# Forward pass of two adaptively normalised transformer blocks with mixed attention layers

A Trainium2 kernel in Tile, and a series of changes to it. Each change is traced through the code, then its result is given.

Weights stream from HBM in the order of ITEMS: load() fetches them, process() consumes them by index, and split() turns a weight into a high and a low F32R part, so that mm3 can form a product from three TensorE matmuls. Modulation items go through ada(), which accumulates on VectorE and leaves a fin in pend; the fin sums over partitions with a matmul and stores into col0, ada_col or grow. Attention runs through pipeline(), which emits the stages P, S, M, N, T and V of successive units and spreads a list of fill steps between them. SBUF tiles share slots by tag, PSUM has four slots of tag A and two each of B and C, and a tile takes its slot at its first write. Semaphores are derived from the tile accesses, so what the code has to get right is the order in which it emits writes, reads and slot reuse.

## The inputs

The reference program's inputs, by name, type and shape:

~~~text
x: float32 [1, 512, 1024]
c: float32 [1, 1024]
rel_bias: float32 [32, 8]
norm_g: float32 [2, 1024]
ada_w: float32 [2, 1024, 3072]
ada_b: float32 [2, 3072]
attn_w_in: float32 [1, 1024, 3336]
attn_sinks: float32 [1, 8]
attn_b_f: float32 [1, 8]
attn_w_out: float32 [1, 1024, 1024]
lru_w_in: float32 [1, 1024, 2048]
lru_conv_w: float32 [1, 4, 1024]
lru_conv_b: float32 [1, 1024]
lru_w_a: float32 [1, 8, 128, 128]
lru_b_a: float32 [1, 1024]
lru_w_x: float32 [1, 8, 128, 128]
lru_b_x: float32 [1, 1024]
lru_lambda: float32 [1, 1024]
lru_w_out: float32 [1, 1024, 1024]
final_g: float32 [1024]
c_2: float32 [1, 1024]
rel_bias_2: float32 [32, 16]
ada_w_2: float32 [2, 1024, 6144]
ada_b_2: float32 [2, 6144]
ln_g_2: float32 [2, 2, 1024]
ln_b_2: float32 [2, 2, 1024]
ev_w_in_2: float32 [1, 1024, 2528]
ev_w_out_2: float32 [1, 1024, 1024]
nsa_pe_k_2: float32 [1, 32, 64]
nsa_pe_v_2: float32 [1, 32, 64]
nsa_w1_k_2: float32 [1, 2048, 256]
nsa_w2_k_2: float32 [1, 256, 64]
nsa_w1_v_2: float32 [1, 2048, 256]
nsa_w2_v_2: float32 [1, 256, 64]
dsa_kv_norm_2: float32 [1, 128]
dsa_w_uk_2: float32 [1, 128, 8, 64]
dsa_w_uv_2: float32 [1, 128, 8, 64]
od_w_in_2: float32 [1, 1024, 3072]
od_w_out_2: float32 [1, 1024, 1024]
diff_lam_2: float32 [1, 4, 64]
diff_subln_2: float32 [1, 128]
mlp_w1_2: float32 [2, 1024, 4096]
mlp_w2_2: float32 [2, 4096, 1024]
~~~

## The kernel

This version passes the check below. Parts that the changes do not touch are left out, as marked.

~~~python
import math
from contextlib import ExitStack
import numpy as np
import concourse.bass as bass
import concourse.tile as tile
from concourse import mybir
from concourse._compat import with_exitstack
F32 = mybir.dt.float32
F32R = mybir.dt.float32r
AF = mybir.ActivationFunctionType
OP = mybir.AluOpType
AX = mybir.AxisListType
PSUM = bass.MemoryType.PSUM
DRAM = bass.MemoryType.DRAM
D = 1024
S = 512
KC = D // 128
NB = S // 128
BIG = 1e30
GONE = -3e38
ALPHA = 4.0 ** 0.25
LAMBDA_INIT = 0.8 - 0.6 * math.exp(-0.3)
BL = 640
NCMP = 31
TOPK = 128
MLP_CHUNKS = (8, 8, 8, 4, 4)
RAW_W = 1040
def _t(a, n=128):
    return ((a, a + n),)
def _pair(base, j):
    return _t(base + j * 64, 64) + _t(base + (j + 4) * 64, 64)
# ... lines 32 to 39 left out
def _ada_src(s):
    return (f"ada_w/{s}", 0) if s < 2 else (f"ada_w_2/{(s - 2) // 2}", 3 * D * (s % 2))
def _ada_cols(s):
    src, b = _ada_src(s)
    return [("c", src, _t(b + j * 128) + _t(b + D + j * 128), (s, j, k)) for j in range(KC) for k in range(2)]
def _ada_row(s):
    src, b = _ada_src(s)
    return [("r", src, _t(b + 2 * D + q * 256, 256), (s, q, k)) for q in range(4) for k in range(2)]
def _w(src, *tiles):
    return [("w", src, t, None) for t in tiles]
def _cols(src, start, n):
    return _w(src, *[_t(start + 128 * i) for i in range(n)])
def _tm(src, *groups):
    return [("t", src, g, k) for g in groups for k in range(2)]
def _out(src, k0, c, scale=None):
    return [("o", src, (k0 + g, half), scale) for half in range(2) for g in range(0, c, 2)]
def _mlp(l, s):
    items, k = [], 0
    for n, c in enumerate(MLP_CHUNKS):
        last = n == len(MLP_CHUNKS) - 1
        items += _cols(f"mlp_w1_2/{l}", 128 * k, c) + _out(f"mlp_w2_2/{l}", k, c, s if last else None)
        k += c
    return items
# ... lines 63 to 94 left out
def _width(it):
    kind, src, p, extra = it
    if kind == "o":
        return 2 * 512
    if kind == "n":
        return p[1] * extra
    return {"w": KC, "k": 1}.get(kind, KC // 2) * sum(b - a for a, b in p)
ITEMS = _items()
VECS = [("c", 8), ("c2", 8), ("ng", 16), ("adab", 6 * 16), ("cw", 32), ("cb", 8), ("ba", 8), ("bx", 8), ("lam", 8),
        ("fg", 8), ("lng", 32), ("lnb", 32), ("sub", 1), ("pek", 16), ("pev", 16), ("w2k", 128), ("w2v", 128)]
ROWS = [("fg", 1024), ("lng", 4096), ("lnb", 4096), ("gate", 6144), ("sink", 8), ("bf", 8), ("kvn", 128), ("lam", 256)]
CSTS = [("ident", 128), ("ones", 128), ("tri", 128), ("cmask", 128), ("cm", 128)]
def _offsets(spec):
    d, o = {}, 0
    for n, w in spec:
        d[n] = (o, w)
        o += w
    return d, o
VOFF, NV = _offsets(VECS)
ROFF, NR = _offsets(ROWS)
COFF, NCST = _offsets(CSTS)
def _bucket(n):
    n = np.maximum(n, 0)
    nf = np.maximum(n, 1).astype(np.float32)
    large = 16 + (np.log(nf / np.float32(16)) / np.float32(math.log(8.0)) * np.float32(16)).astype(np.int32)
    return np.where(n < 16, n, np.minimum(large, 31))
# ... lines 121 to 123 left out
    def put(n, a):
        o, w = COFF[n]
        c[:, o:o + w] = a.reshape(128, w)
# ... lines 127 to 143 left out
def _arrays(i):
    def mat(src):
        name, l = src.split("/")
        return i[name][int(l)]
# ... lines 148 to 170 left out
    def col(v):
        return v.reshape(-1, 128).T
# ... lines 173 to 177 left out
    def pe(a):
        return a[0].reshape(16, 2, 64).transpose(1, 2, 0).reshape(128, 16)
    vec = {"c": col(i["c"][0]), "c2": col(i["c_2"][0]), "ng": col(i["norm_g"].reshape(-1)), "adab": np.concatenate(ab, 1),
# ... lines 181 to 185 left out
           "w2v": i["nsa_w2_v_2"][0].reshape(2, 128, 64).transpose(1, 0, 2).reshape(128, 128)}
    row = {"fg": i["final_g"], "lng": i["ln_g_2"], "lnb": i["ln_b_2"], "gate": np.concatenate(gate), "sink": i["attn_sinks"][0],
           "bf": i["attn_b_f"][0], "kvn": i["dsa_kv_norm_2"][0], "lam": i["diff_lam_2"][0]}
    cst, oh = _constants()
    return {
        "x": i["x"][0].reshape(NB, 128, D).transpose(1, 0, 2).reshape(128, NB * D),
        "wts": w,
        "vec": np.concatenate([vec[n] for n, _ in VECS], axis=1),
        "row": np.concatenate([row[n].reshape(-1) for n, _ in ROWS])[None, :],
        "tab": np.concatenate([i["rel_bias"], i["rel_bias_2"]], axis=1),
        "lruw": np.stack([i["lru_w_a"][0], i["lru_w_x"][0]]).transpose(2, 0, 1, 3).reshape(128, 2048),
        "cst": cst,
        "oh": oh,
    }
@with_exitstack
def tile_two_blocks(ctx: ExitStack, tc: tile.TileContext, A: dict, out: bass.AP, dbg=None):
    nc = tc.nc
    V, ACT, G, PE = nc.vector, nc.scalar, nc.gpsimd, nc.tensor
    ctx.enter_context(tc.manual_schedule())
    sb = ctx.enter_context(tc.tile_pool(name="sb", bufs=1))
    pp = ctx.enter_context(tc.tile_pool(name="pp", bufs=1, space=PSUM))
    dr = ctx.enter_context(tc.tile_pool(name="dr", bufs=1, space=DRAM))
    count = [0]
    def tl(shape, tag, bufs=1, dt=F32):
        count[0] += 1
        return sb.tile(shape, dt, tag=tag, bufs=bufs, name=f"{tag}_{count[0]}")
    NPS = {"A": 4, "B": 2, "C": 2}
    def pt_(tag):
        count[0] += 1
        return pp.tile([128, 512], F32, tag=tag, bufs=NPS[tag], name=f"ps{tag}_{count[0]}")
    def buf(k, dt=F32):
        return tl([128, KC, S], f"P{k}", 1, dt)
    def new_h(k):
        return buf(k, F32R), buf(k + 1, F32R)
    def show(name, ap):
        if dbg is not None and name in dbg:
            nc.sync.dma_start(dbg[name], ap)
    vec = tl([128, NV], "vec")
    G.dma_start(vec, A["vec"])
    x = tl([128, NB, D], "x")
    for tb in range(NB):
        G.dma_start(x[:, tb, :], A["x"][:, tb * D:(tb + 1) * D])
    cst = tl([128, NCST], "cst")
    G.dma_start(cst, A["cst"])
    def vc(name, a=0, n=None):
        o, w = VOFF[name]
        return vec[:, o + a:o + (w if n is None else a + n)]
    def cc(name):
        o, w = COFF[name]
        return cst[:, o:o + w]
    def row_ap(name, a, n, parts=128):
        o, w = ROFF[name]
        r = A["row"]
        return bass.AP(tensor=r.tensor, offset=r.offset + o + a, ap=[[0, parts], [1, n]])
    ident, ones, tri, cmask, cm = (cc(n) for n in ("ident", "ones", "tri", "cmask", "cm"))
    srow = tl([128, 8 + 8 + 128], "srow")
    G.dma_start(srow, row_ap("sink", 0, 144))
    sink, bfrow, kvn = srow[:, 0:8], srow[:, 8:16], srow[:, 16:144]
    half_neg = tl([128, 1], "expo")
    V.memset(half_neg, -0.5)
    mneg = tl([128, 1], "mneg")
    V.memset(mneg, -1.0 / D)
    def small(n, tag="sm", bufs=8):
        return tl([128, n], f"{tag}{n}", bufs)
    def rsqrt(o, v):
        n = v.shape[-1]
        G.tensor_tensor(o, v, half_neg.to_broadcast([128, n]) if n > 1 else half_neg, OP.pow)
    cact = tl([128, 16], "cact")
    cth = small(16)
    ACT.activation(cth, vc("c", 0, 16), AF.Tanh, scale=0.5)
    V.scalar_tensor_tensor(cact, cth, 1.0, vc("c", 0, 16), OP.add, OP.mult)
    V.tensor_scalar(cact, cact, 0.5, None, OP.mult)
    NRAW, NHI, LOOK = 3, 4, 2
    woff = [0]
    for it in ITEMS:
        woff.append(woff[-1] + _width(it))
    is_w = [it[0] in "wtok" for it in ITEMS]
    word, n = [], 0
    for f in is_w:
        word.append(n)
        n += f
    st = {"loaded": 0, "proc": 0, "acc": None, "adaps": "C"}
    raw, hl = {}, {}
    ready, released, done = [], set(), [False] * len(ITEMS)
    ada_col, grow, pend = {}, {}, []
    def load():
        while st["loaded"] < len(ITEMS) and (st["loaded"] < NRAW or done[st["loaded"] - NRAW]):
            i = st["loaded"]
            w = _width(ITEMS[i])
            raw[i] = tl([128, RAW_W], "wraw", NRAW)
            nc.sync.dma_start(raw[i][:, :w], A["wts"][:, woff[i]:woff[i] + w])
            st["loaded"] = i + 1
    def split(i):
        w = _width(ITEMS[i])
        kind, src, p, s = ITEMS[i]
        if kind == "o" and s is not None:
            flush()
            f = slice(p[1] * 512, p[1] * 512 + 512)
            v = raw[i][:, :w].rearrange("p (k n) -> p k n", k=2)
            G.tensor_tensor(v, v, grow[s][:, None, f].to_broadcast([128, 2, 512]), OP.mult)
        h, l = tl([128, RAW_W], "whi", NHI, F32R), tl([128, RAW_W], "wlo", NHI, F32R)
        ACT.copy(h[:, :w], raw[i][:, :w])
        V.tensor_tensor(l[:, :w], raw[i][:, :w], h.bitcast(F32)[:, :w], OP.subtract)
        hl[i] = h, l
    def flush():
        while pend:
            pend.pop(0)()
    def ada(i):
        kind, src, p, (s, j, kh) = ITEMS[i]
        c0 = (0 if s < 2 else 8) + 4 * kh
        r = raw[i][:, :4 * 256].rearrange("p (k n) -> p k n", k=4)
        if kh == 0:
            while len(pend) >= 1:
                pend.pop(0)()
            st["acc"] = tl([128, 256], "adacc", 2)
        acc = st["acc"]
        for k in range(4):
            if k + kh == 0:
                V.tensor_scalar(acc, r[:, k, :], cact[:, c0:c0 + 1], None, OP.mult)
            else:
                V.scalar_tensor_tensor(acc, r[:, k, :], cact[:, c0 + k:c0 + k + 1], acc, OP.mult, OP.add)
        if kh == 0:
            return
        if kind == "c":
            if s > 0 and j == 0:
                ada_col[s] = tl([128, 2, 8], "adac", 4)
            def fin():
                ps = pt_(st["adaps"])
                for q in range(2):
                    PE.matmul(ps[:, q:q + 1], acc[:, q * 128:q * 128 + 128], ones[:, 0:1], start=True, stop=True)
                if s == 0:
                    first_cols(j, ps)
                else:
                    V.tensor_copy(ada_col[s][:, :, j], ps[:, 0:2])
        else:
            if j == 0:
                grow[s] = tl([128, D], "grow")
                G.dma_start(grow[s], row_ap("gate", s * D, D))
            def fin():
                ps = pt_(st["adaps"])
                PE.matmul(ps[:, :256], ones, acc, start=True, stop=True)
                g = grow[s][:, j * 256:j * 256 + 256]
                V.scalar_tensor_tensor(g, ps[:, :256], 0.0 if s < 2 else 1.0, g, OP.add, OP.add)
        pend.append(fin)
    class Weight:
        def __init__(self, i):
            self.i = i
            w = _width(ITEMS[i])
            if is_w[i]:
                k = {"w": KC, "t": 4, "o": 2, "k": 6}[ITEMS[i][0]]
                self.h, self.l = (t[:, :w].rearrange("p (k n) -> p k n", k=k) for t in hl[i])
            else:
                self.h = raw[i][:, :w].rearrange("p (k n) -> p k n", k=ITEMS[i][2][1])
    def can(i):
        return not is_w[i] or word[i] < NHI or word[i] - NHI in released
    def process():
        i = st["proc"]
        load()
        assert st["loaded"] > i and can(i), (i, ITEMS[i])
        if ITEMS[i][0] in "cr":
            ada(i)
            done[i] = True
        else:
            if is_w[i]:
                split(i)
                done[i] = True
            ready.append(i)
        st["proc"] = i + 1
        load()
    def ahead():
        while st["proc"] < len(ITEMS) and len(ready) < LOOK and st["loaded"] > st["proc"] and can(st["proc"]):
            process()
    def get():
        flush()
        while not ready:
            process()
        w = Weight(ready.pop(0))
        ahead()
        return w
    def rel(w):
        if is_w[w.i]:
            released.add(word[w.i])
        else:
            done[w.i] = True
            load()
        ahead()
    def mm3(ps, lh, ll, rh, rl, start, stop):
        PE.matmul(ps, lh, rh, start=start, stop=False)
        PE.matmul(ps, lh, rl, start=False, stop=False)
        PE.matmul(ps, ll, rh, start=False, stop=stop)
    def fm_k(ps, w, h, k, t0=0, n=S):
        mm3(ps[:, t0:t0 + n], w.h[:, k, :], w.l[:, k, :], h[0][:, k, t0:t0 + n], h[1][:, k, t0:t0 + n], k == 0, k == KC - 1)
    def tm_half(ps, w, n, h, tb, kh):
        t = slice(tb * 128, tb * 128 + 128)
        for k in range(4):
            mm3(ps[:, :n], h[0][:, 4 * kh + k, t], h[1][:, 4 * kh + k, t], w.h[:, k, :n], w.l[:, k, :n],
                k + kh == 0, k + kh == 4)
    late, defer = [], []
    def run_late():
        while late:
            late.pop(0)()
    def run_deferred(n=None):
        for _ in range(len(defer) if n is None else n):
            defer.pop(0)()
    def fm_steps(h, ev):
        box = {}
        def a():
            n = len(defer)
            box["w"], box["ps"] = get(), pt_("A")
            for k in range(4):
                fm_k(box["ps"], box["w"], h, k)
            run_deferred(n)
        def b():
            for k in range(4, KC):
                fm_k(box["ps"], box["w"], h, k)
            rel(box["w"])
            late.append(lambda: ev(box["ps"]))
        return [a, b]
    def tm_steps(h, n, ev):
# ... lines 405 to 418 left out
        return [step(tb) for tb in range(NB)]
    def run(steps):
        for f in steps:
            f()
            run_late()
    def fm_group(h, evacs):
        for ev in evacs:
            run(fm_steps(h, ev))
    def copy_to(dst, scale=None):
        def ev(ps):
            if scale is None:
                ACT.copy(dst, ps)
            else:
                ACT.mul(dst, ps, scale)
        return ev
    def rms(src, dst, eps):
        ss, v, rs = small(1), small(1), small(1)
        ACT.activation(dst, src, AF.Square, accum_out=ss)
        V.tensor_scalar(v, ss, 1.0 / D, eps, OP.mult, OP.add)
        rsqrt(rs, v)
        V.tensor_scalar(dst, src, rs, None, OP.mult)
# ... lines 440 to 447 left out
    def to_h(half, n, sc, bc, h):
        for b in range(4):
# ... lines 450 to 454 left out
            for q in range(2):
# ... lines 456 to 463 left out
                V.tensor_tensor(h[1][:, c, t], f[:, :256], h[0].bitcast(F32)[:, c, t], OP.subtract)
    def split_to(h, c, f):
        ACT.copy(h[0][:, c, :], f)
        V.tensor_tensor(h[1][:, c, :], f, h[0].bitcast(F32)[:, c, :], OP.subtract)
# ... lines 468 to 482 left out
    def opening(s, n, h, g, b, pieces):
        box = {}
        def a():
            flush()
            box["m"] = mod_cols(s, g, b)
            to_h(0, n, *box["m"], h)
        def rest():
            ws, pss = {}, {}
            for half in range(2):
                if half:
                    to_h(1, n, *box["m"], h)
                i = 0
                while i < len(pieces):
                    if pieces[i][0] == "tm":
                        n_, e = pieces[i][1]
                        if half == 0:
                            ws[i] = [get(), get()]
                        for tb in (2 * half, 2 * half + 1):
                            ps = pt_("A")
                            for kh in range(2):
                                tm_half(ps, ws[i][kh], n_, h, tb, kh)
                                if tb == NB - 1:
                                    rel(ws[i][kh])
                            e(tb, ps)
                        i += 1
                        continue
                    js = [j for j in (i, i + 1) if j < len(pieces) and pieces[j][0] == "fm"]
                    if half == 0:
                        for j in js:
                            ws[j], pss[j] = get(), pt_("A")
                    for k in range(KC):
                        for j in js:
                            fm_k(pss[j], ws[j], h, k, half * 256, 256)
                    if half:
                        for j in js:
                            rel(ws[j])
                            pieces[j][1](pss[j])
                    i += len(js)
        return a, rest
    def accumulate(s, tb, f, ps, alpha):
        t = tl([128, 512], "h32", 3)
        V.tensor_tensor(t, ps, grow[s][:, f], OP.mult)
        if alpha is None:
            V.tensor_tensor(x[:, tb, f], x[:, tb, f], t, OP.add)
        else:
            V.scalar_tensor_tensor(x[:, tb, f], x[:, tb, f], alpha, t, OP.mult, OP.add)
    def out_steps(s, y, k0, alpha):
        box = {}
        def step(half, tb):
            f, t = slice(half * 512, half * 512 + 512), slice(tb * 128, tb * 128 + 128)
            def go():
                if tb == 0:
                    box[half] = [get(), get()]
                ps = pt_("A")
                for k in range(4):
                    w = box[half][k // 2]
                    mm3(ps, y[0][:, k0 + k, t], y[1][:, k0 + k, t], w.h[:, k % 2, :], w.l[:, k % 2, :], k == 0, k == 3)
                    if tb == NB - 1 and k % 2:
                        rel(w)
                late.append(lambda: accumulate(s, tb, f, ps, alpha))
            return go
        return [step(half, tb) for half in range(2) for tb in range(NB)]
    def out_chunk(s, y, c, alpha):
        for half in range(2):
            pss = [pt_("A") for _ in range(NB)]
            for g in range(0, c, 2):
                w = get()
                for tb in range(NB):
                    t = slice(tb * 128, tb * 128 + 128)
                    for k in range(2):
                        mm3(pss[tb], y[0][:, g + k, t], y[1][:, g + k, t], w.h[:, k, :], w.l[:, k, :], g + k == 0, g + k == c - 1)
                rel(w)
            for tb in range(NB):
                accumulate(s, tb, slice(half * 512, half * 512 + 512), pss[tb], alpha)
    def out_last(y, k0, fin, mid=None):
        ws = [get() for _ in range(4)]
        for tb in range(NB):
            t = slice(tb * 128, tb * 128 + 128)
            sums = small(2)
            for half in range(2):
                f = slice(half * 512, half * 512 + 512)
                ps = pt_("A")
                for k in range(4):
                    w = ws[2 * half + k // 2]
                    mm3(ps, y[0][:, k0 + k, t], y[1][:, k0 + k, t], w.h[:, k % 2, :], w.l[:, k % 2, :], k == 0, k == 3)
                    if tb == NB - 1 and k % 2:
                        rel(w)
                V.tensor_tensor_reduce(x[:, tb, f], ps, x[:, tb, f], scale=1.0, scalar=0.0, op0=OP.add, op1=OP.add,
                                       accum_out=sums[:, half:half + 1])
                if tb == NB - 1 and half == 0 and mid is not None:
                    mid()
            fin(tb, sums)
    def row(name, k):
        t = tl([128, D], "bias", 2)
        G.dma_start(t, row_ap(name, k * D, D))
        return t
    def affine(g, b):
        for tb in range(NB):
            G.tensor_tensor(x[:, tb, :], x[:, tb, :], g, OP.mult)
            if b is not None:
                G.tensor_tensor(x[:, tb, :], x[:, tb, :], b, OP.add)
    tab = tl([33, 24], "tab")
    V.memset(tab, 1.0)
    G.dma_start(tab[0:32, :], A["tab"])
    ohb = tl([128, KC, S], "P2").rearrange("p a b -> p (a b)")
    oh, bsb = ohb[0:33, 0:2 * BL], ohb[0:16, 2 * BL:4 * BL]
    G.dma_start(oh, A["oh"])
    for k, (c0, n) in enumerate(((8, 16), (0, 8))):
        for a in range(0, BL, 512):
            w = min(512, BL - a)
            ps = pt_("C")
            PE.matmul(ps[:n, :w], tab[:, c0:c0 + n], oh[:, k * BL + a:k * BL + a + w], start=True, stop=True)
            ACT.copy(bsb[:n, k * BL + a:k * BL + a + w], ps[:n, :w])
    brow = dr.tile([24, BL], F32, name="brow")
    G.dma_start(brow[0:8, :], bsb[:8, BL:])
    G.dma_start(brow[8:24, :], bsb[:16, :BL])
    brep = dr.tile([24, 128, BL], F32, name="brep")
    r0 = brow[0:1, :]
    def replicate(h0, n):
        G.dma_start(brep[h0:h0 + n], bass.AP(tensor=r0.tensor, offset=r0.offset + h0 * BL, ap=[[BL, n], [0, 128], [1, BL]]))
    def bias_pair(ha, hb, n=512):
        t = tl([128, 2, 512], "bias", 2)
        for k, h in enumerate((ha, hb)):
            b = brep[h]
            G.dma_start(t[:, k, :n], bass.AP(tensor=b.tensor, offset=b.offset + 127, ap=[[BL - 1, 128], [1, n]]))
        return t
    def pipeline(units, fill=(), need=None):
        fill, n = list(fill), len(units)
        total, taken = len(fill), 0
        def pop(upto):
            nonlocal taken
            while taken < min(upto, total):
                fill[taken]()
                taken += 1
        if units:
            units[0]["P"]()
        for i in range(n + 3):
            if i < n:
                units[i]["S"]()
            if 0 <= i - 2 < n:
                units[i - 2]["N"]()
            if i < n:
                units[i]["M"]()
            if i + 1 < n:
                units[i + 1]["P"]()
            pop(total * (2 * i + 1) // (2 * n + 4))
            if 0 <= i - 2 < n:
                units[i - 2]["T"]()
            run_late()
            pop(total * (2 * i + 2) // (2 * n + 4))
            if 0 <= i - 3 < n:
                units[i - 3]["V"]()
            run_late()
        while taken < total:
            pop(taken + 1)
            run_late()
    def qk(ps, q, k):
        PE.matmul(ps, q, k, start=True, stop=True)
    def softmax_front(segs, z, ps, m, l):
        for i, g in enumerate(segs):
# ... lines 643 to 648 left out
    def transposes(z, b, lo, hi_, dst, eng):
        ps = pt_("B")
        for c in range(lo, hi_, 128):
            PE.transpose(ps[:, c:c + 128], z[:, b, c:c + 128], ident)
        (ACT.copy if eng else V.tensor_copy)(dst[:, b, lo:hi_], ps[:, lo:hi_])
    def unit(segs, pv_blocks, coef=None, before=None, sums=None, finish=None):
        u = {}
        nseg = len(segs)
        def p_():
            u["z"] = tl([128, 2, 512], "z", 4)
            before(u["z"], segs)
        def s_():
            u["ps"] = [pt_("A"), pt_("A")]
            for g in segs:
                qk(u["ps"][g["b"]][:, g["o"]:g["o"] + g["n"]], g["q"], g["k"])
        def m_():
            u["m"], u["l"] = small(nseg, "sg"), small(nseg, "sg")
            softmax_front(segs, u["z"], u["ps"], u["m"], u["l"])
            if sums is not None:
                sums(segs, u["m"], u["l"])
# ... lines 669 to 676 left out
        def t_():
            u["pt"] = tl([128, 2, 512], "pt", 2)
            for b in range(2):
                gs = [g for g in segs if g["b"] == b]
                transposes(u["z"], b, min(g["o"] for g in gs), max(g["o"] + g["n"] for g in gs), u["pt"], True)
        def v_():
            for b, c, v, o, start, stop in pv_blocks:
                PE.matmul(o(), v, u["pt"][:, b, c:c + 128], start=start, stop=stop)
            if finish is not None:
                finish()
        u.update(P=p_, S=s_, M=m_, N=n_, T=t_, V=v_)
        return u
    def halves(b):
        return slice(64 * b, 64 * b + 64)
    QGROUPS = ((3,), (2, 0), (1,))
    def dense_unit(qbs, q, k, v, before, pvo, coef=None, first=True, last=True, finish=None):
        segs, blocks = [], []
        for b in range(2):
            o = 0
            for qb in qbs:
                n = (qb + 1) * 128
                segs.append(dict(b=b, o=o, n=n, q=q[halves(b), qb * 128:qb * 128 + 128], k=k[halves(b), 0:n], qb=qb))
                o += n
        for g in segs[:len(qbs)]:
            for kb in range(g["qb"] + 1):
                for b in range(2):
                    blocks.append((b, g["o"] + kb * 128, v(b, kb), pvo(b, g["qb"]), first and kb == 0, last and kb == g["qb"]))
        return unit(segs, blocks, coef, before, None, finish)
    pvs = {}
    def pv_out(j, b, qb):
        def o():
            if j not in pvs:
                pvs[j] = pt_("C")
            return pvs[j][halves(b), qb * 128:qb * 128 + 128]
        return o
    def causal_bias(ha, hb):
        bt = {}
        def before(z, segs):
            if not bt:
                bt[0] = bias_pair(ha, hb)
            for g in segs:
                g["bias"] = bt[0][:, g["b"], 512 - g["n"]:512]
        return before
    load()
    nst = tl([128, NB, D], "acc")
    for tb in range(NB):
        rms(x[:, tb, :], nst[:, tb, :], 1e-6)
    replicate(0, 8)
    nsink = tl([128, 8], "nsink")
    V.tensor_scalar(nsink, sink, -1.0, None, OP.mult)
    col0, one_b = tl([128, 2, 8], "modc", 2), tl([128, 8], "adab1")
    o0 = VOFF["adab"][0]
    V.tensor_scalar(one_b, vec[:, o0 + 8:o0 + 16], 1.0, None, OP.add)
    def first_cols(j, ps):
        V.tensor_tensor(col0[:, 0, j:j + 1], ps[:, 0:1], vec[:, o0 + j:o0 + j + 1], OP.add)
        V.scalar_tensor_tensor(col0[:, 1, j:j + 1], ps[:, 1:2], one_b[:, j:j + 1], vc("ng", j, 1), OP.add, OP.mult)
    h = new_h(0)
    fa, fb = buf(2), buf(3)
    ee = tl([128, 6, S], "e")
    aq, bq = fa[:, 0:4, :], fa[:, 4:8, :]
    ak, bk, av = fb[:, 0, :], fb[:, 1:5, :], fb[:, 5, :].rearrange("p (a b) -> p a b", a=NB)
    gates = [ee[:, c, :] for c in range(6)] + [fb[:, 6, :], fb[:, 7, :]]
    first_ps = [pt_("A") for _ in range(4)] + [pt_("C") for _ in range(2)]
    st["adaps"] = "B"
    def first_h(j):
        ps = pt_("B")
        for tb in range(NB):
            PE.transpose(ps[:, tb * 128:tb * 128 + 128], nst[:, tb, j * 128:j * 128 + 128], ident)
        f = tl([128, 512], "h32", 3)
        ACT.activation(f, ps, AF.Identity, bias=col0[:, 0, j:j + 1], scale=col0[:, 1, j:j + 1])
        split_to(h, j, f)
    held = None
    for j in range(KC + 1):
        w = None
        if j < KC:
            while not ready:
                process()
            flush()
            first_h(j)
            w = get()
        if held is not None:
            for t in range(6):
                k = j - 1
                mm3(first_ps[t], held.h[:, t, :], held.l[:, t, :], h[0][:, k, :], h[1][:, k, :], k == 0, k == KC - 1)
            rel(held)
        held = w
    st["adaps"] = "C"
    for j in range(4):
        ACT.mul(aq[:, j, :], first_ps[j], -0.125)
    ac = tl([128, NB, D], "acc")
    bv = ac[:, 0:2, :].rearrange("p a b -> p (a b)").rearrange("p (t c) -> p t c", t=NB)
    avT = ac[:, 2, 0:512]
    V.tensor_copy(ak, first_ps[4])
    V.tensor_copy(avT, first_ps[5])
    def av_transpose():
        ps = pt_("B")
        for tb in range(NB):
            PE.transpose(ps[:, tb * 128:tb * 128 + 128], avT[:, tb * 128:tb * 128 + 128], ident)
        V.tensor_copy(av, ps.rearrange("p (a b) -> p a b", a=NB))
    defer.append(av_transpose)
    ftok = tl([128, NB, 8], "ftok")
    def ev_f(tb, ps):
        V.tensor_tensor(ftok[:, tb, :], ps[:, 0:8], bfrow, OP.add)
        ACT.copy(bv[:, tb, 0:252], ps[:, 8:260])
    def softplus_neg(o, v, n):
        t1, t2, t3, t4 = (small(n, "spl", 4) for _ in range(4))
        V.tensor_scalar(t1, v, -1.0, None, OP.mult)
        V.tensor_tensor(t2, t1, v, OP.min)
        ACT.activation(t2, t2, AF.Exp)
        V.tensor_scalar(t3, t2, 2.0, None, OP.add)
        V.reciprocal(t3, t3)
        V.tensor_tensor(t2, t2, t3, OP.mult)
        V.tensor_tensor(t3, t2, t2, OP.mult)
        V.tensor_scalar(t4, t3, 2.0 / 19, 2.0 / 17, OP.mult, OP.add)
        for d in (15, 13, 11, 9, 7, 5, 3, 1):
            V.tensor_tensor(t4, t4, t3, OP.mult)
            V.tensor_scalar(t4, t4, 2.0 / d, None, OP.add)
        V.tensor_tensor(t2, t2, t4, OP.mult)
        V.scalar_tensor_tensor(o, t1, 0.0, t2, OP.max, OP.add)
    nlogf, nftot = tl([128, NB, 8], "nlogf"), tl([128, NB, 8], "nftot")
    frow = dr.tile([8, S], F32, name="frow")
    def forget_sums():
        softplus_neg(nlogf.rearrange("p a b -> p (a b)"), ftok.rearrange("p a b -> p (a b)"), 32)
        def sums():
            ps = pt_("B")
            for tb in range(NB):
                for t2 in range(tb + 1):
                    PE.matmul(ps[:, tb * 8:tb * 8 + 8], tri if t2 == tb else ones, nlogf[:, t2, :], start=t2 == 0, stop=t2 == tb)
            V.tensor_copy(nftot, ps[:, 0:32].rearrange("p (a b) -> p a b", a=NB))
            def rows():
                ps = pt_("B")
                for tb in range(NB):
                    PE.transpose(ps[0:8, tb * 128:tb * 128 + 128], nftot[:, tb, :], ident)
                fs = tl([8, S], "h32", 3)
                V.tensor_scalar(fs, ps[0:8, :], -1.0, None, OP.mult)
                G.dma_start(frow, fs)
            defer.append(rows)
        defer.append(sums)
    def silu_to(dst):
        def ev(ps):
            th = tl([128, 512], "h32", 3)
            ACT.activation(th, ps, AF.Tanh, scale=0.5)
            V.scalar_tensor_tensor(dst, th, 1.0, ps, OP.add, OP.mult)
        return ev
    def stage(j):
        def fin():
            ACT.copy(fa[:, j, :], pvs[j])
        return fin
    units = []
    for j in range(4):
        bt = {}
        def before(z, segs, j=j, bt=bt):
            if not bt:
                bt[0] = bias_pair(j, j + 4, 256)
            for g in segs:
                g["bias"] = bt[0][:, g["b"], 256 - g["n"]:256]
                g["init"] = nsink[:, j + 4 * g["b"]:j + 4 * g["b"] + 1]
        def sums(segs, m, l, j=j):
            es = small(4, "sg")
            for b in range(2):
                ACT.activation(es[:, 2 * b:2 * b + 2], m[:, 2 * b:2 * b + 2], AF.Exp, bias=sink[:, j + 4 * b:j + 4 * b + 1], scale=1.0)
            V.tensor_tensor(l, l, es, OP.add)
# ... lines 839 to 883 left out
        def f():
            if not y:
                y.extend(new_h(0))
            t = tl([128, 512], "h32", 3)
            V.scalar_tensor_tensor(t, fa[:, c, :], 0.5, gates[c], OP.mult, OP.mult)
            split_to(y, c, t)
# ... lines 890 to 910 left out
    L = {}
    def lru_front(c):
        def ev(ps):
# ... lines 914 to 923 left out
            for j in range(3):
                V.scalar_tensor_tensor(xc, xp[:, j:j + 512], vc("cw", 8 * j + c, 1), xc, OP.mult, OP.add)
            def rest():
                pr, pi = pt_("B"), pt_("B")
                PE.matmul(pr, wax[0][:, c, :], xc, start=True, stop=True)
                PE.matmul(pi, wax[1][:, c, :], xc, start=True, stop=True)
                rt, t = xp[:, 512:1024], xp[:, 0:512]
                a, w, gx = (L[n][:, c % 4, :] for n in ("a", "w", "gx"))
                ACT.activation(rt, pr, AF.Tanh, bias=hb[:, c:c + 1], scale=0.5)
                it = tl([128, 512], "h32", 3)
                ACT.activation(it, pi, AF.Tanh, bias=hb[:, 8 + c:9 + c], scale=0.5)
                ACT.activation(t, rt, AF.Tanh, bias=sp4[:, c:c + 1], scale=sp4[:, c:c + 1])
                ACT.activation(a, rt, AF.Exp, bias=sp4[:, c:c + 1], scale=sp4[:, c:c + 1])
                V.scalar_tensor_tensor(gx, it, 1.0, xc, OP.add, OP.mult)
                ACT.activation(it, a, AF.Square)
                V.scalar_tensor_tensor(w, it, 1.0, t, OP.add, OP.mult)
# ... lines 940 to 942 left out
        def f():
            for c in range(c4, c4 + 4):
                ACT.activation(L["w"][:, c % 4, :], L["w"][:, c % 4, :], AF.Sqrt, scale=-0.25)
            for c in range(c4, c4 + 4):
                V.tensor_tensor(L["gx"][:, c % 4, :], L["gx"][:, c % 4, :], L["w"][:, c % 4, :], OP.mult)
                V.tensor_tensor_scan(L["hs"][:, c, :], L["a"][:, c % 4, :], L["gx"][:, c % 4, :], 0.0, OP.mult, OP.add)
        return f
    op_a, op_b = opening(1, n1, h, vc("ng", 8, 8), None, [("fm", lru_front(0)), ("fm", lru_front(1))])
    def fin(tb, sums):
        rms(x[:, tb, :], n1[:, tb, :], 1e-6)
# ... lines 953 to 962 left out
    def lru_gate(c):
        def ev(ps):
            th = tl([128, 512], "h32", 3)
            ACT.activation(th, ps, AF.Tanh, scale=0.5)
            V.scalar_tensor_tensor(th, th, 1.0, ps, OP.add, OP.mult)
            V.scalar_tensor_tensor(L["hs"][:, c, :], L["hs"][:, c, :], 0.5, th, OP.mult, OP.mult)
        return ev
# ... lines 970 to 1005 left out
        def tr():
            pb = pt_("B")
            for q in range(2):
                PE.transpose(pb[:, q * 128:q * 128 + 128], ik2[:, q, :], ident)
            ACT.copy(ikT[:, tb * 128:tb * 128 + 128], pb[:, 0:128])
            ACT.copy(ckT[:, tb * 128:tb * 128 + 128], pb[:, 128:256])
        defer.append(tr)
    def iq_to(j):
        def ev(ps):
            if not B2:
                B2["fa"], B2["fb"] = buf(2), buf(3)
            ACT.copy(B2["fb"][:, j, :], ps)
        return ev
    op_a, op_b = opening(2, x, h, vc("fg"), None, [("tm", (224, ev_first)), ("fm", iq_to(0)), ("fm", iq_to(1))])
    def fin(tb, sums):
        rms_in_place(tb)
# ... lines 1022 to 1041 left out
    rounds = []
    def top_round(qb, last):
        def f():
            m8 = small(8)
            V.max(m8, isc[qb])
            V.match_replace(isc[qb], m8, isc[qb], GONE)
            if last:
                V.tensor_scalar(isc[qb], isc[qb], GONE, BIG, OP.not_equal, OP.mult)
# ... lines 1050 to 1073 left out
    def top(n):
        for _ in range(min(n, len(rounds))):
            rounds.pop(0)()
# ... lines 1077 to 1157 left out
    def ev_v(tb, ps):
        ACT.copy(vs[:, tb, :], ps[:, 0:128])
        ACT.copy(vw[:, tb, :], ps[:, 128:256])
        top(1)
# ... lines 1162 to 1201 left out
                def fin():
                    pb = pt_("B")
                    for b in range(2):
                        PE.transpose(pb[:, b * 128:b * 128 + 128], zt[:, 0, b * 128:b * 128 + 128], ident)
                    ACT.copy(pct[:, :, t], pb[:, 0:256].rearrange("p (a b) -> p a b", a=2))
# ... lines 1207 to 1215 left out
    def finish_plain(c):
        def fin():
            if not y:
                y.extend(new_h(0))
            ACT.copy(y[0][:, c, :], pvs[c])
            V.tensor_tensor(y[1][:, c, :], pvs[c], y[0].bitcast(F32)[:, c, :], OP.subtract)
        return fin
# ... lines 1223 to 1226 left out
        def coef(br, hp=hp):
            def f(segs, r):
                nq_ = len(segs) // 2
                for i in range(nq_):
                    V.tensor_tensor(r[:, i:i + nq_ + 1:nq_], r[:, i:i + nq_ + 1:nq_],
                                    gt[:, segs[i]["qb"], 3 * hp + br:3 * hp + br + 13:12], OP.mult)
            return f
# ... lines 1234 to 1269 left out
    def ln_fin(tb, sums):
        layer_norm(x[:, tb, :], sums)
    def ln_cols(k):
        return vc("lng", 8 * k, 8), vc("lnb", 8 * k, 8)
# ... lines 1274 to 1293 left out
    D4 = {}
    def qk_to(c, which, scale):
        def ev(ps):
            if not D4:
                D4["q"], D4["k"] = buf(0), buf(1)
            copy_to(D4[which][:, c, :], scale)(ps)
        return ev
    h4 = {}
    def op4_a():
        h4["h"] = new_h(2)
        h4["a"], h4["b"] = opening(4, x, h4["h"], *ln_cols(1), [("fm", qk_to(0, "q", -0.125)), ("fm", qk_to(0, "k", None)),
                                                                ("fm", qk_to(1, "q", -0.125)), ("fm", qk_to(1, "k", None))])
        h4["a"]()
# ... lines 1307 to 1329 left out
    def diff_unit(hd, qbs, before, split_steps):
# ... lines 1331 to 1339 left out
        def p_():
            u["z"] = tl([128, 2, 512], "z", 4)
            before(u["z"], segs)
        def s_():
            u["ps"] = [pt_("A"), pt_("A")]
            for i in range(m):
                for g in (segs[i], segs[m + i]):
                    b, qb = g["b"], g["qb"]
                    qk(u["ps"][b][:, g["o"]:g["o"] + g["n"]], fa[halves(b), hd, qb * 128:qb * 128 + 128], fb[halves(b), hd, 0:g["n"]])
        def m_():
            u["m"], u["l"] = small(2 * m, "sg"), small(2 * m, "sg")
            softmax_front(segs, u["z"], u["ps"], u["m"], u["l"])
# ... lines 1352 to 1360 left out
        def t_():
            u["pt"] = tl([128, 2, 512], "pt", 2)
            transposes(u["z"], 0, 0, width, u["pt"], True)
        def v_():
            if hd not in pvs:
                pvs[hd] = pt_("C")
            for g in segs[:m]:
                qb = g["qb"]
                for kb in range(qb + 1):
                    PE.matmul(pvs[hd][:, qb * 128:qb * 128 + 128], u["pt"][:, 0, g["o"] + kb * 128:g["o"] + kb * 128 + 128],
                              ac[:, kb, hd * 128:hd * 128 + 128], start=kb == 0, stop=kb == qb)
            if qbs == QGROUPS[0]:
                run_deferred()
            if qbs == QGROUPS[-1]:
                ps = pvs[hd]
                o = tl([128, 512], "h32", 3)
                ss = small(4, "sg")
                for q in range(NB):
                    ACT.activation(o[:, q * 128:q * 128 + 128], ps[:, q * 128:q * 128 + 128], AF.Square, accum_out=ss[:, q:q + 1])
                V.tensor_scalar(ss, ss, 1.0 / 128, 1e-5, OP.mult, OP.add)
                rs = small(4, "sg")
                rsqrt(rs, ss)
                V.tensor_tensor(o.rearrange("p (a b) -> p a b", a=NB), ps.rearrange("p (a b) -> p a b", a=NB),
                                rs[:, :, None].to_broadcast([128, NB, 128]), OP.mult)
                def fin():
                    pb = pt_("B")
                    for q in range(NB):
                        PE.transpose(pb[:, q * 128:q * 128 + 128], o[:, q * 128:q * 128 + 128], ident)
                    ACT.activation(fa[:, hd, :], pb, AF.Identity, scale=subc)
                defer.append(fin)
        u.update(P=p_, S=s_, M=m_, N=n_, T=t_, V=v_)
        return u
    y = []
    def staged(c):
        def f():
            if not y:
                y.extend(new_h(2))
            split_to(y, c, fa[:, c, :])
        return f
    units = []
    for hd in range(8):
        before = causal_bias(8 + 2 * hd, 9 + 2 * hd)
        units += [diff_unit(hd, qbs, before, None) for qbs in QGROUPS]
    fill = []
    for hd in range(2, 8):
        fill += fm_steps(h, qk_to(hd, "q", -0.125)) + fm_steps(h, qk_to(hd, "k", None))
    fill += [staged(c) for c in range(4)] + out_steps(4, y, 0, ALPHA)
    pipeline(units, fill)
    run_deferred()
    for c in range(4, 8):
        staged(c)()
    show("y4h", y[0].bitcast(F32).rearrange("p a b -> p (a b)"))
    last_rows = []
    def last_fin(tb, sums):
        if not last_rows:
            last_rows.extend([row("lng", 3), row("lnb", 3)])
        xt = x[:, tb, :]
        nm, ss, v, rs = small(1), small(1), small(1), small(1)
        V.scalar_tensor_tensor(nm, sums[:, 0:1], sums[:, 1:2], mneg, OP.add, OP.mult)
        junk = tl([128, D], "z", 4)
        ACT.activation(junk, xt, AF.Square, bias=nm, accum_out=ss)
        V.scalar_tensor_tensor(xt, xt, nm, last_rows[0], OP.add, OP.mult)
        V.tensor_scalar(v, ss, 1.0 / D, 1e-5, OP.mult, OP.add)
        rsqrt(rs, v)
        for q in range(2):
            f = slice(q * 512, q * 512 + 512)
            V.scalar_tensor_tensor(xt[:, f], xt[:, f], rs, last_rows[1][:, f], OP.mult, OP.add)
            nc.sync.dma_start(out[tb * 128:tb * 128 + 128, f], xt[:, f])
    mlp(5, 2, 0, 2, y, last_fin, None)
_OUT = (1, S, D)
def _build(shapes):
    import concourse.bacc as bacc
    nc = bacc.Bacc("TRN2", target_bir_lowering=False, num_devices=1)
    aps = {n: nc.dram_tensor(f"in_{n}", s, F32, kind="ExternalInput").ap() for n, s in shapes.items()}
    o = nc.dram_tensor("out_0", (S, D), F32, kind="ExternalOutput").ap()
    return nc, aps, o
# ... lines 1437 to 1445 left out
~~~

## The check

Each version is built for the chip and then run in the instruction-level simulator with its race detector on. The run must end, and the outputs must be finite and agree with the reference within bounds. A version can fail by a data race (a PSUM bank conflict among them), a semaphore race, a deadlock, NaN or inf, wrong values, a read of memory that it has not written, or a refusal by the build. The simulator fills memory that was never written with NaN and refuses most reads of bytes that still belong to an earlier tile. Tile gives a tile its slot at its first write; tiles of one tag take their slots in the order in which the code first writes them, while other ready work may be reordered; a deadlock over slots is found when the kernel is built.

## Change 1, to the kernel above

~~~diff
--- before.py
+++ after.py
@@ -268,11 +268,16 @@
     raw, hl = {}, {}
     ready, released, done = [], set(), [False] * len(ITEMS)
     ada_col, grow, pend = {}, {}, []
+    NFIRST = 3 * KC
+    first_raw = [tl([128, 4, 1024], f"P{k}") for k in (2, 3)]
+    def room(i):
+        n = 8 if i < NFIRST else NRAW
+        return i - n < (0 if i < NFIRST else NFIRST) or done[i - n]
     def load():
-        while st["loaded"] < len(ITEMS) and (st["loaded"] < NRAW or done[st["loaded"] - NRAW]):
+        while st["loaded"] < len(ITEMS) and room(st["loaded"]):
             i = st["loaded"]
             w = _width(ITEMS[i])
-            raw[i] = tl([128, RAW_W], "wraw", NRAW)
+            raw[i] = first_raw[i // 4 % 2][:, i % 4, :] if i < NFIRST else tl([128, RAW_W], "wraw", NRAW)
             nc.sync.dma_start(raw[i][:, :w], A["wts"][:, woff[i]:woff[i] + w])
             st["loaded"] = i + 1
     def split(i):
@@ -285,7 +290,7 @@
             G.tensor_tensor(v, v, grow[s][:, None, f].to_broadcast([128, 2, 512]), OP.mult)
         h, l = tl([128, RAW_W], "whi", NHI, F32R), tl([128, RAW_W], "wlo", NHI, F32R)
         ACT.copy(h[:, :w], raw[i][:, :w])
-        V.tensor_tensor(l[:, :w], raw[i][:, :w], h.bitcast(F32)[:, :w], OP.subtract)
+        (G if kind == "k" else V).tensor_tensor(l[:, :w], raw[i][:, :w], h.bitcast(F32)[:, :w], OP.subtract)
         hl[i] = h, l
     def flush():
         while pend:
~~~

The change loads the first NFIRST items into quarters of two first_raw tiles under tags P2 and P3, and gives the subtraction for kind "k" to GpSimd. Two things are to be checked: whether P2 and P3 pass from ohb to first_raw to fa and fb with each tile's last read ahead of the next one's first write, and whether room(i) protects each quarter until it has been read.

`ohb` is first written by `G.dma_start(oh, A["oh"])`, and its last readers, the two `brow` DMAs, stand above `load()`, which makes the first write of both `first_raw` tiles. `fa` and `fb` are first written after the first loop, by `ACT.mul(aq[:, j, :], first_ps[j], -0.125)` and `V.tensor_copy(ak, first_ps[4])`. process() goes by index; the loop needs sixteen "c" items for `col0` and takes eight weights from get(), 24 in all. Items 0 to 23 have therefore had their reads emitted before `fa` or `fb` is written, and both tags pass on in order.

Item i lies in tile `i // 4 % 2`, quarter `i % 4`, a place that returns at i + 8. room(i) asks for `done[i - 8]`, which process() sets only after ada() or split() has emitted its reads, so the next DMA is ordered behind them. A "c" item has 4 * 256 = 1024 columns and a "k" item 6 * 128 = 768, so each fits a quarter. Items 24 to 26 take the three empty wraw slots; later ones ask for `done[i - 3]`. The GpSimd subtraction touches SBUF tiles only, never PSUM.

Verdict: it passes the check.

Result: the version passed the check.

## Change 2, to the kernel above

~~~diff
--- before.py
+++ after.py
@@ -1404,12 +1404,12 @@
     fill = []
     for hd in range(2, 8):
         fill += fm_steps(h, qk_to(hd, "q", -0.125)) + fm_steps(h, qk_to(hd, "k", None))
-    fill += [staged(c) for c in range(4)] + out_steps(4, y, 0, ALPHA)
     pipeline(units, fill)
     run_deferred()
-    for c in range(4, 8):
+    for c in range(8):
         staged(c)()
     show("y4h", y[0].bitcast(F32).rearrange("p a b -> p (a b)"))
+    run(out_steps(4, y, 0, ALPHA))
     last_rows = []
     def last_fin(tb, sums):
         if not last_rows:
~~~

The change takes staged(0) to staged(3) and the out_steps list out of fill and emits them after pipeline and run_deferred(). Two things are to be checked: whether every deferred fin has written fa[:, c, :] before staged(c) reads it, and whether pop, which spreads fill by its total, emits the q and k steps of each hd before s_ of that hd's first unit.

In diff_unit, v_ appends a fin that writes `fa[:, hd, :]` when `qbs == QGROUPS[-1]`, and the next head's v_ at `QGROUPS[0]` calls run_deferred(). Head 7's fin is emitted by the run_deferred() after pipeline. All eight writes therefore precede the moved loop `for c in range(8):`, and the first place holds.

fill now has 6 heads times 4 steps, so total is 24; with n = 24 units the divisor `2 * n + 4` is 52. Head hd starts at unit 3 * hd, and its steps are 4 * (hd - 2) to 4 * (hd - 2) + 3. Before unit 6, 24 * 12 // 52 = 5 steps are out and 4 are needed; before unit 9, 24 * 18 // 52 = 8 and 8 are needed. Before unit 12 it is 24 * 24 // 52 = 11, while head 4 needs 12.

Step 11 is b for head 4's k, whose evacuation writes `D4["k"][:, 4, :]` in `buf(1)`. At i = 12 `units[i]["S"]()` comes before any pop, so qk reads `fb[halves(b), hd, 0:g["n"]]` for head 4 unwritten. That tile took the P1 slot with head 0, so these bytes are still an earlier P1 tile's.

Verdict: it reads memory that it has not written, or goes out of bounds.

Result: the version read memory that it had not written, or went out of bounds.

~~~text
RuntimeError: Attempt to read data for sbuf tensor P1_2103_11060 (id: 1492) accessed memory that's potentially conflicting with
  - P1_1641_8215 (line 211, id: 1129)
~~~

## Change 3, on top of change 1

This one passes the check and is taken as given; later changes start from it.

~~~diff
--- before.py
+++ after.py
@@ -221,12 +221,12 @@
         if dbg is not None and name in dbg:
             nc.sync.dma_start(dbg[name], ap)
     vec = tl([128, NV], "vec")
-    G.dma_start(vec, A["vec"])
+    nc.sync.dma_start(vec, A["vec"])
+    cst = tl([128, NCST], "cst")
+    ACT.dma_start(cst, A["cst"])
     x = tl([128, NB, D], "x")
     for tb in range(NB):
-        G.dma_start(x[:, tb, :], A["x"][:, tb * D:(tb + 1) * D])
-    cst = tl([128, NCST], "cst")
-    G.dma_start(cst, A["cst"])
+        ACT.dma_start(x[:, tb, :], A["x"][:, tb * D:(tb + 1) * D])
     def vc(name, a=0, n=None):
         o, w = VOFF[name]
         return vec[:, o + a:o + (w if n is None else a + n)]
@@ -239,7 +239,6 @@
         return bass.AP(tensor=r.tensor, offset=r.offset + o + a, ap=[[0, parts], [1, n]])
     ident, ones, tri, cmask, cm = (cc(n) for n in ("ident", "ones", "tri", "cmask", "cm"))
     srow = tl([128, 8 + 8 + 128], "srow")
-    G.dma_start(srow, row_ap("sink", 0, 144))
     sink, bfrow, kvn = srow[:, 0:8], srow[:, 8:16], srow[:, 16:144]
     half_neg = tl([128, 1], "expo")
     V.memset(half_neg, -0.5)
@@ -300,9 +299,9 @@
         c0 = (0 if s < 2 else 8) + 4 * kh
         r = raw[i][:, :4 * 256].rearrange("p (k n) -> p k n", k=4)
         if kh == 0:
-            while len(pend) >= 1:
+            while len(pend) >= 2:
                 pend.pop(0)()
-            st["acc"] = tl([128, 256], "adacc", 2)
+            st["acc"] = tl([128, 256], "adacc", 3)
         acc = st["acc"]
         for k in range(4):
             if k + kh == 0:
@@ -361,7 +360,6 @@
         while st["proc"] < len(ITEMS) and len(ready) < LOOK and st["loaded"] > st["proc"] and can(st["proc"]):
             process()
     def get():
-        flush()
         while not ready:
             process()
         w = Weight(ready.pop(0))
@@ -525,6 +523,7 @@
                     i += len(js)
         return a, rest
     def accumulate(s, tb, f, ps, alpha):
+        flush()
         t = tl([128, 512], "h32", 3)
         V.tensor_tensor(t, ps, grow[s][:, f], OP.mult)
         if alpha is None:
@@ -587,20 +586,22 @@
             if b is not None:
                 G.tensor_tensor(x[:, tb, :], x[:, tb, :], b, OP.add)
     tab = tl([33, 24], "tab")
-    V.memset(tab, 1.0)
-    G.dma_start(tab[0:32, :], A["tab"])
-    ohb = tl([128, KC, S], "P2").rearrange("p a b -> p (a b)")
-    oh, bsb = ohb[0:33, 0:2 * BL], ohb[0:16, 2 * BL:4 * BL]
-    G.dma_start(oh, A["oh"])
-    for k, (c0, n) in enumerate(((8, 16), (0, 8))):
-        for a in range(0, BL, 512):
-            w = min(512, BL - a)
-            ps = pt_("C")
-            PE.matmul(ps[:n, :w], tab[:, c0:c0 + n], oh[:, k * BL + a:k * BL + a + w], start=True, stop=True)
-            ACT.copy(bsb[:n, k * BL + a:k * BL + a + w], ps[:n, :w])
     brow = dr.tile([24, BL], F32, name="brow")
-    G.dma_start(brow[0:8, :], bsb[:8, BL:])
-    G.dma_start(brow[8:24, :], bsb[:16, :BL])
+    def bias_rows():
+        ohb = tl([128, 6, S], "e").rearrange("p a b -> p (a b)")
+        oh, bsb = ohb[0:33, 0:2 * BL], ohb[0:16, 2 * BL:4 * BL]
+        G.dma_start(oh, A["oh"])
+        def rest():
+            for k, (c0, n) in enumerate(((8, 16), (0, 8))):
+                for a in range(0, BL, 512):
+                    w = min(512, BL - a)
+                    ps = pt_("B")
+                    PE.matmul(ps[:n, :w], tab[:, c0:c0 + n], oh[:, k * BL + a:k * BL + a + w], start=True, stop=True)
+                    ACT.copy(bsb[:n, k * BL + a:k * BL + a + w], ps[:n, :w])
+            G.dma_start(brow[0:8, :], bsb[:8, BL:])
+            G.dma_start(brow[8:24, :], bsb[:16, :BL])
+            replicate(0, 8)
+        return rest
     brep = dr.tile([24, 128, BL], F32, name="brep")
     r0 = brow[0:1, :]
     def replicate(h0, n):
@@ -724,11 +725,6 @@
         return before
     load()
     nst = tl([128, NB, D], "acc")
-    for tb in range(NB):
-        rms(x[:, tb, :], nst[:, tb, :], 1e-6)
-    replicate(0, 8)
-    nsink = tl([128, 8], "nsink")
-    V.tensor_scalar(nsink, sink, -1.0, None, OP.mult)
     col0, one_b = tl([128, 2, 8], "modc", 2), tl([128, 8], "adab1")
     o0 = VOFF["adab"][0]
     V.tensor_scalar(one_b, vec[:, o0 + 8:o0 + 16], 1.0, None, OP.add)
@@ -749,22 +745,39 @@
             PE.transpose(ps[:, tb * 128:tb * 128 + 128], nst[:, tb, j * 128:j * 128 + 128], ident)
         f = tl([128, 512], "h32", 3)
         ACT.activation(f, ps, AF.Identity, bias=col0[:, 0, j:j + 1], scale=col0[:, 1, j:j + 1])
-        split_to(h, j, f)
-    held = None
-    for j in range(KC + 1):
-        w = None
+        return f
+    held, last = [], None
+    for j in range(KC + 2):
+        if 1 <= j <= KC:
+            flush()
+            f = first_h(j - 1)
         if j < KC:
-            while not ready:
-                process()
-            flush()
-            first_h(j)
-            w = get()
-        if held is not None:
+            process()
+            process()
+        if j == 0:
+            for tb in range(NB):
+                rms(x[:, tb, :], nst[:, tb, :], 1e-6)
+            G.dma_start(srow, row_ap("sink", 0, 144))
+            V.memset(tab, 1.0)
+            G.dma_start(tab[0:32, :], A["tab"])
+            finish_bias = bias_rows()
+        if 1 <= j <= KC:
+            split_to(h, j - 1, f)
+            held.append(get())
+        if j == 3:
+            finish_bias()
+        if j >= 2:
+            w, k = held.pop(0), j - 2
             for t in range(6):
-                k = j - 1
-                mm3(first_ps[t], held.h[:, t, :], held.l[:, t, :], h[0][:, k, :], h[1][:, k, :], k == 0, k == KC - 1)
-            rel(held)
-        held = w
+                mm3(first_ps[t], w.h[:, t, :], w.l[:, t, :], h[0][:, k, :], h[1][:, k, :], k == 0, k == KC - 1)
+            rel(w)
+    nsink = tl([128, 8], "nsink")
+    V.tensor_scalar(nsink, sink, -1.0, None, OP.mult)
+    fa, fb = buf(2), buf(3)
+    ee = tl([128, 6, S], "e")
+    aq, bq = fa[:, 0:4, :], fa[:, 4:8, :]
+    ak, bk, av = fb[:, 0, :], fb[:, 1:5, :], fb[:, 5, :].rearrange("p (a b) -> p a b", a=NB)
+    gates = [ee[:, c, :] for c in range(6)] + [fb[:, 6, :], fb[:, 7, :]]
     st["adaps"] = "C"
     for j in range(4):
         ACT.mul(aq[:, j, :], first_ps[j], -0.125)
@@ -784,7 +797,8 @@
         V.tensor_tensor(ftok[:, tb, :], ps[:, 0:8], bfrow, OP.add)
         ACT.copy(bv[:, tb, 0:252], ps[:, 8:260])
     def softplus_neg(o, v, n):
-        t1, t2, t3, t4 = (small(n, "spl", 4) for _ in range(4))
+        t = tl([128, 512], "h32", 3)
+        t1, t2, t3, t4 = (t[:, n * k:n * k + n] for k in range(4))
         V.tensor_scalar(t1, v, -1.0, None, OP.mult)
         V.tensor_tensor(t2, t1, v, OP.min)
         ACT.activation(t2, t2, AF.Exp)
~~~

## Change 4, on top of change 3

~~~diff
--- before.py
+++ after.py
@@ -299,9 +299,9 @@
         c0 = (0 if s < 2 else 8) + 4 * kh
         r = raw[i][:, :4 * 256].rearrange("p (k n) -> p k n", k=4)
         if kh == 0:
-            while len(pend) >= 2:
+            while len(pend) >= 1:
                 pend.pop(0)()
-            st["acc"] = tl([128, 256], "adacc", 3)
+            st["acc"] = tl([128, 256], "adacc", 2)
         acc = st["acc"]
         for k in range(4):
             if k + kh == 0:
@@ -732,11 +732,6 @@
         V.tensor_tensor(col0[:, 0, j:j + 1], ps[:, 0:1], vec[:, o0 + j:o0 + j + 1], OP.add)
         V.scalar_tensor_tensor(col0[:, 1, j:j + 1], ps[:, 1:2], one_b[:, j:j + 1], vc("ng", j, 1), OP.add, OP.mult)
     h = new_h(0)
-    fa, fb = buf(2), buf(3)
-    ee = tl([128, 6, S], "e")
-    aq, bq = fa[:, 0:4, :], fa[:, 4:8, :]
-    ak, bk, av = fb[:, 0, :], fb[:, 1:5, :], fb[:, 5, :].rearrange("p (a b) -> p a b", a=NB)
-    gates = [ee[:, c, :] for c in range(6)] + [fb[:, 6, :], fb[:, 7, :]]
     first_ps = [pt_("A") for _ in range(4)] + [pt_("C") for _ in range(2)]
     st["adaps"] = "B"
     def first_h(j):
~~~

The change lets no fin wait in pend when ada starts a new accumulation, gives adacc two slots instead of three, and drops the earlier definitions of fa, fb, ee and their views. Two things are to be checked: whether the fin reading an adacc tile is emitted before that slot's next first write, and whether each fin that ada pops finds a free slot under st["adaps"].

ada() takes a new `adacc` tile only at kh == 0, and before that it now pops pend until it is empty. The fin of a pair is appended at kh == 1, so it is emitted, with its matmul reading `acc`, before the next pair's first VectorE write. When a third accumulator asks for the slot of the first, that tile's last reader was emitted before the second one's first write, and two slots suffice. Every fin comes out no later than in the version it starts from, so `col0` and `grow` are filled in time as there.

A fin writes its PSUM tile by matmul and reads it on VectorE inside its own body. While `st["adaps"]` is "B", first_h and rest also write and read each B tile before anything else is emitted, so none stays open. `first_ps[4]` and `first_ps[5]` hold both C slots, but between `st["adaps"] = "C"` and their two `V.tensor_copy` reads no process() or flush() stands. Later, in diff_unit, `pvs` keeps one head open in one C slot, leaving the other, and the passing kernel above already lets ada empty pend in this way. The dropped `fa`, `fb` and `ee` were rebound after the loop without being written.

Verdict: it passes the check.

Result: the version passed the check.

## Change 5, on top of change 3

~~~diff
--- before.py
+++ after.py
@@ -267,16 +267,11 @@
     raw, hl = {}, {}
     ready, released, done = [], set(), [False] * len(ITEMS)
     ada_col, grow, pend = {}, {}, []
-    NFIRST = 3 * KC
-    first_raw = [tl([128, 4, 1024], f"P{k}") for k in (2, 3)]
-    def room(i):
-        n = 8 if i < NFIRST else NRAW
-        return i - n < (0 if i < NFIRST else NFIRST) or done[i - n]
     def load():
-        while st["loaded"] < len(ITEMS) and room(st["loaded"]):
+        while st["loaded"] < len(ITEMS) and (st["loaded"] < NRAW or done[st["loaded"] - NRAW]):
             i = st["loaded"]
             w = _width(ITEMS[i])
-            raw[i] = first_raw[i // 4 % 2][:, i % 4, :] if i < NFIRST else tl([128, RAW_W], "wraw", NRAW)
+            raw[i] = tl([128, RAW_W], "wraw", NRAW)
             nc.sync.dma_start(raw[i][:, :w], A["wts"][:, woff[i]:woff[i] + w])
             st["loaded"] = i + 1
     def split(i):
@@ -289,7 +284,7 @@
             G.tensor_tensor(v, v, grow[s][:, None, f].to_broadcast([128, 2, 512]), OP.mult)
         h, l = tl([128, RAW_W], "whi", NHI, F32R), tl([128, RAW_W], "wlo", NHI, F32R)
         ACT.copy(h[:, :w], raw[i][:, :w])
-        (G if kind == "k" else V).tensor_tensor(l[:, :w], raw[i][:, :w], h.bitcast(F32)[:, :w], OP.subtract)
+        V.tensor_tensor(l[:, :w], raw[i][:, :w], h.bitcast(F32)[:, :w], OP.subtract)
         hl[i] = h, l
     def flush():
         while pend:
@@ -732,11 +727,6 @@
         V.tensor_tensor(col0[:, 0, j:j + 1], ps[:, 0:1], vec[:, o0 + j:o0 + j + 1], OP.add)
         V.scalar_tensor_tensor(col0[:, 1, j:j + 1], ps[:, 1:2], one_b[:, j:j + 1], vc("ng", j, 1), OP.add, OP.mult)
     h = new_h(0)
-    fa, fb = buf(2), buf(3)
-    ee = tl([128, 6, S], "e")
-    aq, bq = fa[:, 0:4, :], fa[:, 4:8, :]
-    ak, bk, av = fb[:, 0, :], fb[:, 1:5, :], fb[:, 5, :].rearrange("p (a b) -> p a b", a=NB)
-    gates = [ee[:, c, :] for c in range(6)] + [fb[:, 6, :], fb[:, 7, :]]
     first_ps = [pt_("A") for _ in range(4)] + [pt_("C") for _ in range(2)]
     st["adaps"] = "B"
     def first_h(j):
~~~

The change loads every item through three wraw slots again, removes first_raw and room, returns all split subtractions to VectorE, and drops the earlier definitions of fa, fb and ee. Two things are to be checked: whether the done[st["loaded"] - NRAW] test keeps load() ahead of each direct process() call, and whether ee takes tag e only after the last read of ohb.

process() calls load() before its assert, and items go in index order. For "c" items and for weights in "wtok", process() sets `done[i]` itself. The first loop processes the "c" pairs for `col0`, the six-block weights it takes from get() and, near its end, items 24 to 27 ("t" weights and "r" items), so when item i is due, `done[i - 3]` is set and i is loaded. Items 24 to 26 ask for done[21] to done[23], and from 27 on the test equals what room(i) asked. can() does not look at load(), and ahead() finds its test `st["loaded"] > st["proc"]` true for these items in both versions, as process() ends with load(), so the sequence stays that of the version it starts from. Each wraw slot is rewritten only after item i - 3 has had its reads emitted.

`ohb` takes tag e at j == 0 with `G.dma_start(oh, A["oh"])`. finish_bias() at j == 3 emits its last accesses, the matmuls on `oh` and the two DMAs out of `bsb`. The remaining `ee` is created after the loop, so its first write follows them; the removed `ee` was never written and never held the slot. P2 and P3 are no longer used before `fa` and `fb`, and VectorE can form every `l` from SBUF operands.

Verdict: it passes the check.

Result: the version passed the check.
